# A change to a kernel

A Trainium2 kernel in raw Bass. Each change is traced through the code before it is run; then its result is given, and at the end why.

## The inputs

From the reference program:

~~~python
D_MODEL = 1024
BATCH = 1
SEQ = 1024
DEPTH = 2
DEC_BATCH = 8
DEC_SEQ = 1
PAST_LEN = 1024
PAGE_SIZE = 128
N_POOL_LAYERS = DEPTH // 2
N_ATTN_LAYERS = DEPTH - N_POOL_LAYERS
POOL_WINDOWS = (2, 4, 8, 16)
POOL_GROUP_W = D_MODEL // len(POOL_WINDOWS)
POOL_HIST = max(POOL_WINDOWS) - 1
D_FF = 2816
CONV_W = 3
ATTN_GROUPS = ((128, 1), (512, 4), (2048, 16))
N_GROUPS = len(ATTN_GROUPS)
HEADS_PER_GROUP = 8
HEAD_DIM = 64
ROT_DIM = HEAD_DIM // 4
ROPE_THETA = 500000.0
ATTN_BLOCK = 128
NORM_EPS = 1e-6
NEG_INF = -1e30
kernel_name = "yoco_pool_dilated_decoder_step"
_drawn_inputs = setup_inputs
def setup_inputs(seed: int = 0) -> dict:
    key = jax.random.key(seed)
    ks = jax.random.split(key, 22)
    f32 = jnp.float32
    def nrm(k, shape, s):
        return jax.random.normal(k, shape, f32) * s
    qkv_w = N_GROUPS * HEADS_PER_GROUP * HEAD_DIM
    out_w = HEADS_PER_GROUP * HEAD_DIM
    kv_shape = lambda win: (DEC_BATCH, min(win, PAST_LEN), 2, HEADS_PER_GROUP, HEAD_DIM)
    return {
        'x_prompt': nrm(ks[0], (BATCH, SEQ, D_MODEL), 1.0),
        'x_sample': nrm(ks[1], (DEC_BATCH, DEC_SEQ, D_MODEL), 1.0),
        'state_pool': nrm(ks[2], (N_POOL_LAYERS, DEC_BATCH, POOL_HIST, D_MODEL), 1.0),
        'state_conv': nrm(ks[3], (DEPTH, DEC_BATCH, CONV_W - 1, 2 * D_FF), 1.0),
        'cache_kv_w128': nrm(ks[4], kv_shape(ATTN_GROUPS[0][0]), 1.0),
        'cache_kv_w512': nrm(ks[5], kv_shape(ATTN_GROUPS[1][0]), 1.0),
        'cache_kv_w2048': nrm(ks[6], kv_shape(ATTN_GROUPS[2][0]), 1.0),
        'g_pool': 1.0 + nrm(ks[7], (N_POOL_LAYERS, D_MODEL), 0.05),
        'w_pool': nrm(ks[8], (N_POOL_LAYERS, len(POOL_WINDOWS), POOL_GROUP_W, POOL_GROUP_W), POOL_GROUP_W ** -0.5),
        'pool_scale': 1.0 + nrm(ks[9], (N_POOL_LAYERS, D_MODEL), 0.05),
        'g_ffn': 1.0 + nrm(ks[10], (DEPTH, D_MODEL), 0.05),
        'w_up': nrm(ks[11], (DEPTH, D_MODEL, 2 * D_FF), D_MODEL ** -0.5),
        'conv_w': nrm(ks[12], (DEPTH, CONV_W, 2 * D_FF), CONV_W ** -0.5),
        'conv_b': nrm(ks[13], (DEPTH, 2 * D_FF), 0.01),
        'w_down': nrm(ks[14], (DEPTH, D_FF, D_MODEL), D_FF ** -0.5),
        'g_kv': 1.0 + nrm(ks[15], (D_MODEL,), 0.05),
        'w_kv': nrm(ks[16], (D_MODEL, 2 * qkv_w), D_MODEL ** -0.5),
        'k_gain': 1.0 + nrm(ks[17], (HEAD_DIM,), 0.05),
        'g_attn': 1.0 + nrm(ks[18], (N_ATTN_LAYERS, D_MODEL), 0.05),
        'w_q': nrm(ks[19], (N_ATTN_LAYERS, D_MODEL, qkv_w), D_MODEL ** -0.5),
        'q_gain': 1.0 + nrm(ks[20], (N_ATTN_LAYERS, HEAD_DIM), 0.05),
        'w_o': nrm(ks[21], (N_ATTN_LAYERS, out_w, D_MODEL), out_w ** -0.5),
    }
def setup_inputs(seed=0):
    import zlib
    import numpy as np
    out = dict(_drawn_inputs(seed))
    spreads = {}
    factors = {'conv_b': 6.611, 'g_attn': 8.0, 'q_gain': 8.0}
    for name, (base, spread) in spreads.items():
        noise = np.random.default_rng([zlib.crc32(name.encode()), seed]).standard_normal(out[name].shape)
        drawn = base * np.exp(spread * noise) if base else spread * noise
        out[name] = jnp.asarray(drawn.astype(out[name].dtype))
    for name, factor in factors.items():
        out[name] = (out[name] * factor).astype(out[name].dtype)
    return out
~~~

## The kernel

This version passes the check below. Parts that the changes do not touch are left out, as marked.

~~~python
from contextlib import ExitStack
import numpy as np
import concourse.bass as bass
import concourse.mybir as mybir
P = 128
D = 1024
T = 1024
NS = 8
N = T + NS
NC = 3
NW = N // NC
KC = D // P
F = 2816
NF = F // P
NB = NF // 2
LAST = NB - 1
SLABS = 3 * NF
DEPTH = 2
# ... lines 19 to 25 stand in the diff
HD = 64
QW = HEADS * HD
DIL = (1, 4, 16)
HW = QW // 2
OW = QW + 2 * HEADS
SK = 129 + 129 + 65
EPS = 1e-6
NEG = -1e30
F32 = mybir.dt.float32
# ... lines 35 to 39 left out
G_POOL, G_SCALE, G_FFN, G_KV, G_ATTN = 0, KC, 2 * KC, 4 * KC, 5 * KC
def build(nc, a, o):
    with ExitStack() as ctx:
        def sem(name):
            return ctx.enter_context(nc.semaphore(name))
        def sb(name, shape, dt=F32, scope=ctx):
            return scope.enter_context(nc.sbuf_tensor(name, shape, dt))
        ps = ctx.enter_context(nc.psum_tensor("ps", [P, 8, 512], F32))
        x = sb("x", [P, KC, N])
# ... lines 49 to 62 stand in the diff
        rtok = sb("rtok", [P, 9])
        rtmp = sb("rtmp", [P, 4, 9])
        stage = sb("stage", [P, 3, 1024])
        r1 = ExitStack()
        xh = sb("xh", [P, KC, N], F32R, r1)
# ... lines 68 to 74 stand in the diff
        vA = sb("vA", [88, 3, P], F32, r1)
        vB = sb("vB", [88, P], F32, r1)
        vC = sb("vC", [48, P], F32, r1)
        r1.close()
        r1 = ExitStack()
        qt = sb("qt", [P, 2, QW], F32, r1)
        kvt = sb("kvt", [P, 4, 2 * QW], F32, r1)
        qT = sb("qT", [P, 2, QW], F32, r1)
        kT = sb("kT", [P, 3, QW], F32, r1)
        prob = sb("prob", [P, 2, 1024], F32, r1)
        probT = sb("probT", [P, 2, 1024], F32, r1)
        osb = sb("osb", [P, 3, OW], F32, r1)
        maskf = sb("maskf", [P, 3, P], F32, r1)
# ... lines 88 to 90 left out
        samp = sb("samp", [P, 84], F32, r1)
        r1.close()
        r1 = ExitStack()
# ... lines 94 to 99 left out
        sb("region1", [P, 2 * KC, N], F32, ctx)
        r2 = ExitStack()
        wh = sb("wh", [P, 3, 1024], F32R, r2)
        wl = sb("wl", [P, 3, 1024], F32R, r2)
        ua = sb("ua", [P, 2 + N], F32, r2)
        ub = sb("ub", [P, 2 + N], F32, r2)
        ca = sb("ca", [P, N], F32, r2)
        cb = sb("cb", [P, N], F32, r2)
        gh = sb("gh", [P, 2, N], F32R, r2)
        gl = sb("gl", [P, 2, N], F32R, r2)
# ... lines 110 to 117 stand in the diff
        wp1l = sb("wp1l", [P, KC, HW], F32R, r2)
        sb("over_w1", [P, 2048], F32, r2)
        wp0h = sb("wp0h", [P, KC, HW], F32R, r2)
        wp0l = sb("wp0l", [P, KC, HW], F32R, r2)
        sb("over_u", [P, 36], F32, r2)
        wp2h = sb("wp2h", [P, KC, HW], F32R, r2)
        wp2l = sb("wp2l", [P, KC, HW], F32R, r2)
        sb("over_g", [P, 32], F32, r2)
        kn = sb("kn", [P, 3, QW], F32, r2)
        rot = sb("rot", [P, 2, 9, 16], F32, r2)
# ... lines 128 to 131 left out
        r2 = ExitStack()
# ... lines 133 to 156 left out
        diag = kc[:, 0, :]
# ... lines 158 to 160 left out
        kvs = nc.dram_tensor("kvs", [GROUPS, N, 2, QW], F32, kind="Internal").ap()
        qs = nc.dram_tensor("qs", [GROUPS, N, QW], F32, kind="Internal").ap()
        os_ = nc.dram_tensor("os_", [GROUPS, T, OW], F32, kind="Internal").ap()
        in_id, in_ph, in_xs, in_v, in_ch = (sem(n) for n in ("in_id", "in_ph", "in_xs", "in_v", "in_ch"))
        in_x = [sem(f"in_x{i}") for i in range(4)]
        set0 = sem("set0")
        pro_pe = sem("pro_pe")
        pro_v = sem("pro_v")
        pro_a = sem("pro_a")
        vec = sem("vec")
# ... lines 171 to 184 stand in the diff
        tl_out = sem("tl_out")
        split_sq, split_acc = sem("split_sq"), sem("split_acc")
        split_hi, split_lo = sem("split_hi"), sem("split_lo")
        class Split:
            def __init__(self, n):
                self.sq = self.hi = self.lo = KC * n
                self.acc = (KC - 1) * n
        ffn_stage = [sem(f"ffn_stage{i}") for i in range(3)]
        ct_out = [sem(f"ct_out{i}") for i in range(2)]
        class Ffn:
            def __init__(self, L):
# ... lines 196 to 199 left out
                self.lo = sem(n + "lo")
# ... lines 201 to 215 left out
        split = [Split(0), Split(1), Split(2)]
        ffn = [Ffn(0), Ffn(1)]
# ... lines 218 to 257 left out
        def wait(e, s, v):
            if not isinstance(v, int) or v > 0:
                e.wait_ge(s, v)
        def bank3(s):
            return ps[:, 3 * s:3 * s + 3, 0:NW]
        def cols3(t):
            return t.rearrange("p (c n) -> p c n", c=NC)
        def group(pe, bank0, parts, pre=None):
            for i, (w, m) in enumerate(parts):
                if pre:
                    pre(i)
                for c in range(NC):
                    mm = pe.matmul(ps[:, bank0 + c, 0:NW], w, m[:, c * NW:(c + 1) * NW],
                                   start=(i == 0), stop=(i == len(parts) - 1))
            return mm
        def three(w_hi, w_lo, m_hi, m_lo):
            return [(w_hi, m_hi), (w_hi, m_lo), (w_lo, m_hi)]
        def act_split(act, S, d, gain):
            if d >= 3:
                act.wait_ge(split_acc, S.acc + d - 2)
            nc.scalar.activation(acc[:, :] if d == 0 else sq[:, d % 2, 0:N], x[:, d, :], ACT.Square).then_inc(split_sq, 1)
            if gain is None:
                nc.scalar.activation(xh[:, d, :], x[:, d, :], ACT.Copy).then_inc(split_hi, 1)
            else:
                nc.scalar.activation(xh[:, d, :], x[:, d, :], ACT.Copy,
                                     scale=gT[:, gain + d:gain + d + 1]).then_inc(split_hi, 1)
        def dve_split(v, S, d, gain):
            v.wait_ge(split_hi, S.hi + d + 1)
            if gain is None:
                nc.vector.tensor_tensor(xl[:, d, :], x[:, d, :], xh[:, d, :].bitcast(F32), ALU.subtract).then_inc(split_lo, 1)
            else:
                nc.vector.scalar_tensor_tensor(out=xl[:, d, :], in0=x[:, d, :], scalar=gT[:, gain + d:gain + d + 1],
                                               in1=xh[:, d, :].bitcast(F32), op0=ALU.mult,
                                               op1=ALU.subtract).then_inc(split_lo, 1)
        def pool_split(g, S):
            for d in range(1, KC):
                g.wait_ge(split_sq, S.sq + d + 1)
                if d >= 2:
                    g.wait_ge(split_acc, S.acc + d - 1)
                nc.gpsimd.tensor_tensor(acc[:, :], acc[:, :], sq[:, d % 2, 0:N], ALU.add).then_inc(split_acc, 1)
        CH = 16
        def sp_start(sp):
            sp.dma_start(ident[:, :], a["ident"]).then_inc(in_id, 16)
            for i in range(4):
# ... lines 302 to 307 stand in the diff
            sp.dma_start(vC[G_KV:G_KV + KC, :], a["g_kv"].rearrange("(c p) -> c p", p=P)).then_inc(in_v, 16)
# ... lines 309 to 383 stand in the diff
            v.wait_ge(s, n + 1)
            nc.vector.tensor_tensor(t, y, y, ALU.mult).then_inc(s, 1)
            v.wait_ge(s, n + 2)
            nc.vector.scalar_tensor_tensor(out=t, in0=t, scalar=-0.5, in1=m, op0=ALU.mult, op1=ALU.mult).then_inc(s, 1)
# ... lines 388 to 557 stand in the diff
            w = a["w_up"][L].rearrange("(k p) n -> p k n", p=P)
            return w[:, :, bass.ds(f * P + half * F, P)]
        def down_src(L, f):
            return a["w_down"][L][bass.ds(f * P, P), :]
        def sp_ffn(sp, L, S, begin):
            def load(n, slot, src, up):
                if isinstance(n, int) and n < 3:
                    begin(sp, n)
                else:
                    sp.wait_ge(S.hi, n - 2)
                    sp.wait_ge(S.lo, n - 2)
                dst = stage[:, slot, :]
                if up:
                    dst = dst.rearrange("p (k n) -> p k n", k=KC)
                sp.dma_start(dst, src).then_inc(ffn_stage[slot], 16)
# ... lines 573 to 590 left out
        def act_slab(act, S, j, k, free):
            act.wait_ge(ffn_stage[slot_of(k)], 32 * j + (S.stage + 16 * ((2 + k) // 3 + 1)))
            for s, v in free:
                wait(act, s, v)
            nc.scalar.activation(wh[:, slot_of(k), :], stage[:, slot_of(k), :], ACT.Copy).then_inc(S.hi, 1)
        def dve_slab(v, S, j, k):
            v.wait_ge(S.hi, 6 * j + 3 + k)
            nc.vector.tensor_tensor(wl[:, slot_of(k), :], stage[:, slot_of(k), :], wh[:, slot_of(k), :].bitcast(F32),
                                    ALU.subtract).then_inc(S.lo, 1)
        def pe_up(pe, S, slot, slab, sset, free, Sx=None):
            pe.wait_ge(S.lo, slab + 1)
            if free is not None:
                pe.wait_ge(*free)
            parts = []
# ... lines 605 to 607 left out
            def pre(i):
                if Sx is not None and i % 3 == 0:
                    pe.wait_ge(split_lo, Sx.lo + i // 3 + 1)
            group(pe, 3 * sset, parts, pre).then_inc(S.up, 1)
        def pe_down(pe, S, j, slots, slabs, baseA, baseB, after=None):
            pe.wait_ge(S.lo, slabs)
            pe.wait_ge(S.gl, 2 * j + 2)
            for d in range(KC):
                pe.wait_ge(*((S.A, baseA + d // 2) if d % 2 == 0 else (S.B, baseB + d // 2)))
                parts = []
# ... lines 618 to 621 left out
                group(pe, 3 * (d % 2), parts).then_inc(S.down, 1)
                if after is not None:
                    after(d)
        def pe_ffn(pe, L, S, Sx, freeA, after=None):
            pe_up(pe, S, 0, 0, 0, freeA, Sx)
            pe.wait_ge(split_acc, Sx.acc + KC - 1)
# ... lines 628 to 649 left out
        def pe_conv_tails(pe, S, some):
            pe.wait_ge(S.ut, 2 * NF)
# ... lines 652 to 657 left out
        def evac(v, S, u, up, sset, free):
            v.wait_ge(S.up, up)
            nc.vector.tensor_tensor(cols3(u[:, 2:2 + N]), bank3(sset), cols3(rb[:, :]), ALU.mult).then_inc(free, 1)
        def keep_tail(v, S, u, half, f, free, n):
            v.wait_ge(free, n)
            nc.vector.tensor_copy(utail[:, bass.ds(half * NF + f, 1), :].rearrange("p o c -> p (o c)"),
                                  u[:, T:2 + N]).then_inc(S.ut, 1)
        def conv_steps(v, L, S, f):
            def tap(c, u, half, t, own):
# ... lines 667 to 671 left out
                nc.vector.scalar_tensor_tensor(out=c[:, 0:T], in0=u[:, t:t + T], scalar=w, in1=c[:, 0:T],
                                               op0=ALU.mult, op1=ALU.add).then_inc(S.conv, 1)
# ... lines 674 to 676 left out
                nc.vector.scalar_tensor_tensor(out=c[:, T:N], in0=h, scalar=w, in1=c[:, T:N],
                                               op0=ALU.mult, op1=ALU.add).then_inc(S.conv, 1)
# ... lines 679 to 691 left out
        def dve_ffn_slab0(v, S):
            dve_slab(v, S, 0, -2)
        def dve_ffn(v, L, S, finish, meanwhile=None):
# ... lines 695 to 718 left out
            def body(j, last):
# ... lines 720 to 740 left out
                steps = conv_steps(v, L, S, 2 * j + 2)
# ... lines 742 to 753 left out
        def act_tap(act, L, S, f, c, u, half, free, n):
            act.wait_ge(free, n)
            wait(act, S.gl, f)
            nc.scalar.activation(c[:, :], u[:, 2:2 + N], ACT.Identity,
                                 bias=cbT[:, bass.ds(f + L * 2 * NF + half * NF, 1)],
                                 scale=cwT[:, bass.ds(f + (L * 3 + 2) * 2 * NF + half * NF, 1)]).then_inc(S.tap, 1)
# ... lines 760 to 766 left out
        def act_ffn_slab0(act, S, free):
            act_slab(act, S, 0, -2, free)
# ... lines 769 to 811 left out
        MT = [P] * 8 + [NS]
# ... lines 813 to 820 left out
        def sp_project(sp):
# ... lines 822 to 828 left out
            def load(m, g, free=False):
                src = pj_src(m % 12 // 4, m % 4 // 2, m % 2, g, m // 12)
# ... lines 831 to 833 left out
            def body(g, last):
                for u in range(3):
                    for t in range(9):
                        G = 27 * g + 9 * u + t
                        M = MT[t]
# ... lines 839 to 845 left out
                        dst = qs[bass.ds(g, 1), rows, :] if u == 2 else kvs[bass.ds(g, 1), rows, u, :]
# ... lines 847 to 880 left out
        def act_project(act):
# ... lines 882 to 886 left out
            def body(g, last):
                for u in range(3):
                    for t in range(9):
                        for m in pieces_at(u, t, last):
                            pj_piece(act, g, m, True)
                        M, G = MT[t], 27 * g + 9 * u + t
                        if u != 1:
# ... lines 894 to 897 left out
                            nc.scalar.activation(sq[0:M, 0, 0:QW], ps[0:M, t % 3, :], ACT.Square,
                                                 scale=rtok[0:M, t:t + 1]).then_inc(pj_sq, 1)
# ... lines 900 to 904 left out
        def dve_project(v):
# ... lines 906 to 911 left out
            def body(g, last):
                for u in range(3):
                    for t in range(9):
                        for m in pieces_at(u, t, last):
                            pj_piece(v, g, m, False)
                        M, G = MT[t], 27 * g + 9 * u + t
# ... lines 918 to 941 left out
        def pool_project(q):
# ... lines 943 to 945 left out
            with q.Fori(0, GROUPS) as g:
                for u in (0, 2):
                    for t in range(9):
# ... lines 949 to 951 left out
                        t1 = sq[0:M, 1, 0:2 * half].rearrange("p (h e) -> p h e", h=HEADS)
# ... lines 953 to 965 left out
        def pe_project(pe):
            order = [(t, h) for t in range(7) for h in range(2)] + [(7, 0), (8, 0), (7, 1), (8, 1)]
            def body(g, first):
                for u in range(3):
                    for t, h in order:
                        start = first and u == 0
                        M, G, tok = MT[t], 27 * g + 9 * u + t, slice(t * P, t * P + MT[t])
# ... lines 973 to 1025 left out
        WIN = (128, 512, T)
        KV_PARTS = [(g, r, min(P, N - r), name) for g, name in enumerate(("kv_w128", "kv_w512", "kv_w2048"))
# ... lines 1028 to 1205 left out
        def dve_attention(v):
# ... lines 1207 to 1216 left out
            def turned(s, k):
                v.wait_ge(at_tp, 2 * s + 1 + k)
                nc.vector.tensor_copy(kT[:, s % 3, :] if k else qT[:, s % 2, :], ps[:, 7, :]).then_inc(at_tc, 1)
            def maxima(i):
# ... lines 1221 to 1224 left out
                dst = osb[:, s % 3, QW + 4 * (i % 2):QW + 4 * (i % 2) + 4].rearrange("p (h b) -> p b h", b=2)
# ... lines 1226 to 1229 left out
            def outs(i):
                v.wait_ge(at_o, i + 1)
                src = ps[:, 6, :].rearrange("p (q o) -> p q o", q=2)
                dst = osb[:, i // 2 % 3, 256 * (i % 2):256 * (i % 2) + 256].rearrange("p (q o) -> p q o", q=2)
# ... lines 1234 to 1313 left out
        def act_attention(act):
            for i in range(NH + 2):
                if i < NH:
# ... lines 1317 to 1320 left out
                    src = scores_out(i)
# ... lines 1322 to 1367 left out
        def dve_merge(v):
            def first(t):
# ... lines 1370 to 1405 left out
            def lo(t):
# ... lines 1407 to 1467 left out
        def pe_merge(pe):
# ... lines 1469 to 1495 left out
            for d in range(KC):
                if d >= 2:
                    pe.wait_ge(wo_x, d - 1)
                parts = []
                for k in range(4):
                    parts += three(woh[:, k, d * P:(d + 1) * P], wol[:, k, d * P:(d + 1) * P], oTh[:, k, :], oTl[:, k, :])
                group(pe, 3 * (d % 2), parts).then_inc(wo_pe, 1)
        def pe_result(pe, d):
            added(ffn[1], d)(pe)
            if d == 0:
                pe.wait_ge(ffn[1].ct, NF // 2)
# ... lines 1507 to 1512 left out
        def copy_result(e, d, h):
# ... lines 1514 to 1516 left out
            dst, src = yst[:, d % 2, 4 * h:4 * h + 4, :].rearrange("p t n -> p (t n)"), ps[:, 6 + h, :]
            if h:
                nc.vector.tensor_copy(dst, src).then_inc(y_v, 1)
            else:
                nc.scalar.activation(dst, src, ACT.Copy).then_inc(y_a, 1)
# ... lines 1522 to 1530 left out
        def _(sp):
            sp_start(sp)
            def begin0(e, n):
                if n == 1:
                    sp_pool_tails(e)
                if n:
                    e.wait_ge(wp_l, 1)
# ... lines 1538 to 1548 left out
            sp.wait_ge(tl_out, 32)
# ... lines 1550 to 1564 left out
        def _(act):
# ... lines 1566 to 1568 left out
            act.wait_ge(ffn[0].gl, NF)
# ... lines 1570 to 1600 left out
        def _(v):
# ... lines 1602 to 1610 left out
                if d >= 5:
                    copy_result(e, d - 5, 1)
            dve_ffn(v, 1, ffn[1], finish)
            for d in range(3, KC):
                copy_result(v, d, 1)
            v.wait_ge(y_pe, KC + 1)
            nc.vector.tensor_copy(yss.rearrange("p (b n) -> p b n", b=2), ps[0:NS, 0:2, :]).then_inc(y_s, 1)
# ... lines 1618 to 1628 stand in the diff
    c, s = np.cos(ang), np.sin(ang)
    rot = np.stack([np.concatenate([c, c], 1), np.concatenate([-s, s], 1)]).astype(np.float32)
    rot = rot.reshape(2, 9, P, 16).transpose(2, 0, 1, 3)
    q, k = np.arange(P)[:, None], np.arange(P)[None, :]
    masks = np.zeros((P, 3, P), np.float32)
    masks[:, 0][k < q] = NEG
    masks[:, 1][k > q] = NEG
    masks[:, 2][(k > q) | (k // 64 != q // 64)] = NEG
    samp = np.zeros((P, 84), np.float32)
    for s in range(NS):
        for h in range(HEADS):
            samp[32 * (s % 4) + h, s % 4] = 1
            samp[s * HEADS + h, 4 + s] = 1
            samp[s * HEADS + h, 12 + h] = 1
            samp[s, 20 + s * HEADS + h] = 1
    diag = np.zeros((P, QW), np.float32)
# ... lines 1645 to 1651 stand in the diff
    "kv_w128_prompt": (1, 128, 2, HEADS, HD), "kv_w128_sample": (NS, 1, 2, HEADS, HD),
    "kv_w512_prompt": (1, 512, 2, HEADS, HD), "kv_w512_sample": (NS, 1, 2, HEADS, HD),
    "kv_w2048_prompt": (1, T, 2, HEADS, HD), "kv_w2048_sample": (NS, 1, 2, HEADS, HD),
}
def kernel(**inputs):
    import concourse.bacc as bacc
    from concourse.bass_utils import run_bass_kernel_spmd
    nc = bacc.Bacc("TRN2", target_bir_lowering=False, num_devices=1)
    arrays = {"in_" + name: np.ascontiguousarray(v) for name, v in {**inputs, **constants()}.items()}
# ... lines 1661 to 1666 left out
~~~

## The check

Each version is built for the chip and then run in the instruction-level simulator with its race detector on. The run must end, and the outputs must be finite and agree with the reference within bounds. A version can fail by a data race, a semaphore race, a deadlock, NaN or inf, wrong values, a read of memory that it has not written, or a refusal by the build. The simulator fills memory that was never written with NaN and refuses most reads of bytes that still belong to an earlier tile.

## Change 1, to the kernel above

~~~diff
--- before.py
+++ after.py
@@ -19,7 +19,7 @@
 HIST = 15
 TAIL = HIST + NS
 CT = 2 + NS
-PAD = 16
+BW = 144
 WINDOWS = (2, 4, 8, 16)
 GROUPS = 3
 HEADS = 8
@@ -49,14 +49,14 @@
         convh = sb("convh", [P, NF * 2, 32])
         rb = sb("rb", [P, N])
         acc = sb("acc", [P, N])
-        sq = sb("sq", [P, 2, PAD + N])
+        sq = sb("sq", [P, 2, 16 + N])
         ident = sb("ident", [P, P])
         ones = sb("ones", [P, P])
         cwT = sb("cwT", [P, DEPTH * 3 * 2 * NF])
         cbT = sb("cbT", [P, DEPTH * 2 * NF])
         gT = sb("gT", [P, 6 * KC])
         sel = sb("sel", [NS * HIST, 4, NS])
-        invc = sb("invc", [P, 4, PAD])
+        sdiag = sb("sdiag", [NS, 4, NS])
         hsum = sb("hsum", [P, KC, NS])
         utail = sb("utail", [P, 2 * NF, CT])
         ctm = sb("ctm", [CT, 2, 512])
@@ -68,7 +68,7 @@
         xl = sb("xl", [P, KC, N], F32R, r1)
         r1.close()
         r1 = ExitStack()
-        xin = sb("xin", [P, 8, D], F32, r1)
+        sb("over_xh", [P, KC, N], F32, r1)
         xsin = sb("xsin", [NS, D], F32, r1)
         phist = sb("phist", [NS * HIST, D], F32, r1)
         chin = sb("chin", [32, 2 * F], F32, r1)
@@ -110,8 +110,8 @@
         r2.close()
         r2 = ExitStack()
         sb("over_w", [P, 6, 1024], F32, r2)
-        xn = sb("xn", [P, KC, PAD + N], F32, r2)
-        swin = sb("swin", [P, 2, PAD + N], F32, r2)
+        xin = sb("xin", [P, 8, D], F32, r2)
+        band = sb("band", [P, 2, 4, BW], F32, r2)
         r2.close()
         r2 = ExitStack()
         wp1h = sb("wp1h", [P, KC, HW], F32R, r2)
@@ -171,14 +171,10 @@
         ssq = sem("ssq")
         rn = sem("rn")
         rn_a = sem("rn_a")
-        dg = sem("dg")
-        rb_pe = sem("rb_pe")
-        rb_v = sem("rb_v")
+        scl = sem("scl")
         wp_in, wp_h, wp_l = sem("wp_in"), sem("wp_h"), sem("wp_l")
-        xn_v = sem("xn_v")
-        tl_pe, tl_a = sem("tl_pe"), sem("tl_a")
-        win_v, win_p = sem("win_v"), sem("win_p")
-        dif = sem("dif")
+        tl_p, in_gb = sem("tl_p"), sem("in_gb")
+        bd, ds_pe, ds_v, ds_h, ds_l = sem("bd"), sem("ds_pe"), sem("ds_v"), sem("ds_h"), sem("ds_l")
         dif_h, dif_l = sem("dif_h"), sem("dif_l")
         pool_pe, pool_x = sem("pool_pe"), sem("pool_x")
         out_w = sem("out_w")
@@ -302,6 +298,7 @@
                 sp.dma_start(xin[:, 2 * i:2 * i + 2, :], a["x_prompt"][0, 2 * i * P:(2 * i + 2) * P, :].rearrange(
                     "(t p) d -> p t d", p=P)).then_inc(in_x[i], 16)
             sp.dma_start(xsin[:, :], a["x_sample"].rearrange("s o d -> (s o) d")).then_inc(in_xs, 16)
+            sp.dma_start(chin[:, :], a["state_conv"].rearrange("l s j f -> (l s j) f")).then_inc(in_ch, 16)
             for g0, n, src in ((G_POOL, KC, a["g_pool"]), (G_SCALE, KC, a["pool_scale"]), (G_FFN, 2 * KC, a["g_ffn"]),
                                (G_ATTN, KC, a["g_attn"])):
                 sp.dma_start(vC[g0:g0 + n, :], src.rearrange("l (c p) -> (l c) p", p=P)).then_inc(in_v, 16)
@@ -309,75 +306,59 @@
             sp.dma_start(vB[:, :], a["conv_b"].rearrange("l (c p) -> (l c) p", p=P)).then_inc(in_v, 16)
             sp.dma_start(vA[:, :, :], a["conv_w"].rearrange("l j (c p) -> (l j c) p", p=P).rearrange(
                 "(b q) p -> q b p", q=88)).then_inc(in_v, 16)
+            sp.dma_start(band[:, :, :, :], a["band"]).then_inc(in_ph, 16)
             sp.dma_start(sel[:, :, :], a["sel"]).then_inc(in_ph, 16)
-            sp.dma_start(invc[:, :, :], a["invc"]).then_inc(in_ph, 16)
+            sp.dma_start(sdiag[:, :, :], a["sdiag"]).then_inc(in_ph, 16)
             sp.dma_start(phist[:, :], a["state_pool"][0].rearrange("s h d -> (s h) d")).then_inc(in_ph, 16)
             sp.dma_start(stage[:, 1:3, :].rearrange("p s n -> p (s n)").rearrange("p (q e) -> p q e", e=256),
                          a["w_pool"][0].rearrange("g (k p) e -> p (g k) e", p=P)).then_inc(wp_in, 16)
-            sp.dma_start(chin[:, :], a["state_conv"].rearrange("l s j f -> (l s j) f")).then_inc(in_ch, 16)
+            sp.dma_start(acc[:, 0:D], a["g_pool"][0].partition_broadcast(P)).then_inc(in_gb, 16)
             sp.dma_start(o["pool_sample"][0, :, 0:HIST - 1, :], a["state_pool"][0, :, 1:HIST, :]).then_inc(out_w, 16)
             for L in range(DEPTH):
                 sp.dma_start(o["conv_sample"][L, :, 0, :], a["state_conv"][L, :, 1, :]).then_inc(out_w, 16)
         def sp_pool_tails(sp):
-            sp.wait_ge(tl_a, 2)
-            sp.dma_start(o["pool_prompt"][0, 0], acc[0:HIST, 0:D]).then_inc(tl_out, 16)
-            sp.dma_start(o["pool_sample"][0, :, HIST - 1, :], acc[HIST:TAIL, 0:D]).then_inc(tl_out, 16)
+            sp.wait_ge(tl_p, 2)
+            sp.dma_start(o["pool_prompt"][0, 0], rb[P - HIST:P, 0:D]).then_inc(tl_out, 16)
+            sp.dma_start(o["pool_sample"][0, :, HIST - 1, :], sq[0:NS, 1, 0:D]).then_inc(tl_out, 16)
         def pe_start(pe):
             pe.wait_ge(in_id, 16)
-            for g in range(22):
-                b = g % 8
+            for g in range(16):
                 if g >= 8:
                     pe.wait_ge(pro_v if g % 2 == 0 else pro_a, (g - 8) // 2 + 1)
-                if g < 16:
-                    pe.wait_ge(in_x[g // 4], 16)
-                    for i in range(4):
-                        d = 4 * (g % 2) + i
-                        mm = pe.transpose(ps[:, b, i * P:(i + 1) * P], xin[:, g // 2, d * P:(d + 1) * P], ident[:, :])
-                elif g == 16:
-                    pe.wait_ge(in_xs, 16)
-                    for d in range(KC):
-                        mm = pe.transpose(ps[:, b, d * NS:(d + 1) * NS], xsin[:, d * P:(d + 1) * P], ident[0:NS, 0:NS])
-                elif g == 17:
-                    pe.wait_ge(in_v, 16 * 7)
-                    pe.transpose(ps[:, b, 0:48], vC[:, :], ident[0:48, 0:48])
-                    pe.transpose(ps[:, b, 48:136], vB[:, :], ident[0:88, 0:88])
-                    for i in range(3):
-                        mm = pe.transpose(ps[:, b, 136 + 88 * i:224 + 88 * i], vA[:, i, :], ident[0:88, 0:88])
-                elif g == 18:
-                    pe.wait_ge(in_ph, 16 * 3)
-                    for d in range(KC):
-                        mm = pe.matmul(ps[:, b, d * NS:(d + 1) * NS], phist[:, d * P:(d + 1) * P], sel[:, d // 2, :],
-                                       start=True, stop=True)
-                else:
-                    if g == 19:
-                        pe.wait_ge(pro_v, 8)
-                        pe.wait_ge(pro_a, 8)
-                        pe.wait_ge(dg, 9)
-                        pe.wait_ge(set0, 2)
-                        for c in range(NC):
-                            mm = pe.matmul(ps[:, 5 + c, 0:NW], ones[:, :], acc[:, c * NW:(c + 1) * NW],
-                                           start=True, stop=True)
-                        mm.then_inc(rb_pe, 1)
-                        pe.wait_ge(in_ch, 16)
-                    if g == 21:
-                        pe.wait_ge(rb_v, 1)
-                    for i in range(CH * (g - 19), min(CH * (g - 18), 2 * NF)):
-                        c = i - CH * (g - 19)
-                        mm = pe.transpose(ps[:, b, 32 * c:32 * c + 32], chin[:, i * P:(i + 1) * P], ident[0:32, 0:32])
+                pe.wait_ge(in_x[g // 4], 16)
+                for i in range(4):
+                    d = 4 * (g % 2) + i
+                    mm = pe.transpose(ps[:, g % 8, i * P:(i + 1) * P], xin[:, g // 2, d * P:(d + 1) * P], ident[:, :])
+                mm.then_inc(pro_pe, 1)
+            pe.wait_ge(pro_v, 5)
+            pe.wait_ge(in_xs, 16)
+            for d in range(KC):
+                mm = pe.transpose(ps[:, 0, d * NS:(d + 1) * NS], xsin[:, d * P:(d + 1) * P], ident[0:NS, 0:NS])
+            mm.then_inc(pro_pe, 1)
+            pe.wait_ge(pro_a, 5)
+            pe.wait_ge(in_v, 16 * 7)
+            pe.transpose(ps[:, 1, 0:48], vC[:, :], ident[0:48, 0:48])
+            pe.transpose(ps[:, 1, 48:136], vB[:, :], ident[0:88, 0:88])
+            for i in range(3):
+                mm = pe.transpose(ps[:, 1, 136 + 88 * i:224 + 88 * i], vA[:, i, :], ident[0:88, 0:88])
+            mm.then_inc(pro_pe, 1)
+            pe.wait_ge(in_ch, 16)
+            for q in range(3):
+                pe.wait_ge(*((pro_v, 7) if q == 1 else (pro_a, 6 + q // 2)))
+                for i in range(CH * q, min(CH * (q + 1), 2 * NF)):
+                    c = i - CH * q
+                    mm = pe.transpose(ps[:, 3 + q, 32 * c:32 * c + 32], chin[:, i * P:(i + 1) * P], ident[0:32, 0:32])
                 mm.then_inc(pro_pe, 1)
         def pro_copy(g):
-            b = g % 8
             if g < 16:
                 return [(x[:, 4 * (g % 2):4 * (g % 2) + 4, (g // 2) * P:(g // 2 + 1) * P],
-                         ps[:, b, :].rearrange("p (i n) -> p i n", i=4))]
+                         ps[:, g % 8, :].rearrange("p (i n) -> p i n", i=4))]
             if g == 16:
-                return [(x[:, :, T:N], ps[:, b, 0:KC * NS].rearrange("p (i n) -> p i n", i=KC))]
+                return [(x[:, :, T:N], ps[:, 0, 0:KC * NS].rearrange("p (i n) -> p i n", i=KC))]
             if g == 17:
-                return [(gT[:, :], ps[:, b, 0:48]), (cbT[:, :], ps[:, b, 48:136]), (cwT[:, :], ps[:, b, 136:400])]
-            if g == 18:
-                return [(hsum[:, :, :], ps[:, b, 0:KC * NS].rearrange("p (i n) -> p i n", i=KC))]
-            i0, i1 = CH * (g - 19), min(CH * (g - 18), 2 * NF)
-            return [(convh[:, i0:i1, :], ps[:, b, 0:32 * (i1 - i0)].rearrange("p (i n) -> p i n", n=32))]
+                return [(gT[:, :], ps[:, 1, 0:48]), (cbT[:, :], ps[:, 1, 48:136]), (cwT[:, :], ps[:, 1, 136:400])]
+            i0, i1 = CH * (g - 18), min(CH * (g - 17), 2 * NF)
+            return [(convh[:, i0:i1, :], ps[:, 3 + g - 18, 0:32 * (i1 - i0)].rearrange("p (i n) -> p i n", n=32))]
         def newton(v, m, y, t, s, n, s_a, n_a):
             v.wait_ge(s_a, n_a)
             nc.vector.reciprocal(y, y).then_inc(s, 1)
@@ -388,170 +369,203 @@
             v.wait_ge(s, n + 3)
             nc.vector.scalar_tensor_tensor(out=y, in0=t, scalar=1.5, in1=y, op0=ALU.add, op1=ALU.mult).then_inc(s, 1)
             v.wait_ge(s, n + 4)
-        def dve_windows(v, c, buf, s, n, add):
-            cur = xn[:, c, :]
-            k, i = 1, 0
-            first = (n % 2)
-            while k < WINDOWS[c // 2]:
-                dst = buf[:, (first + i) % 2, :]
-                if i:
-                    v.wait_ge(s, n + i)
-                lo = 2 * k - 1
-                add(dst[:, lo:PAD + T], cur[:, lo:PAD + T], cur[:, lo - k:PAD + T - k]).then_inc(s, 1)
-                cur, k, i = dst, 2 * k, i + 1
-            return cur, n + i
-        def window_plan(par):
-            plan, n = {}, 0
-            for g in range(4):
-                steps = g + 1
-                plan[2 * g + par] = (n, (n + steps - 1) % 2, n + steps)
-                n += steps
-            return plan
-        PLAN = {**window_plan(0), **window_plan(1)}
+        def band_bank(c):
+            return 3 + 2 * (c % 2)
+        def mix_bank(d):
+            return 3 if d == KC - 1 else 0
+        def mixed(d):
+            return ps[:, mix_bank(d):mix_bank(d) + 3, 0:NW]
         def dve_start(v):
-            for g in range(0, 16, 2):
+            def stats(t0, t1, n, k):
+                v.wait_ge(ssq, t1)
+                nc.vector.tensor_scalar(rtmp[:, 0, t0:t1], rtmp[:, 3, t0:t1], 1.0 / D, EPS, ALU.mult, ALU.add).then_inc(rn, 1)
+                newton(v, rtmp[:, 0, t0:t1], rtok[:, t0:t1], rtmp[:, 2, t0:t1], rn, n + 1, rn_a, k)
+            def scaled(t):
+                v.wait_ge(pro_pe, 2 * t + 2)
+                nc.vector.tensor_scalar(xin[:, t, :], xin[:, t, :], rtok[:, t:t + 1], None, ALU.mult).then_inc(scl, 1)
+            def turned(g):
                 v.wait_ge(pro_pe, g + 1)
                 for dst, src in pro_copy(g):
                     nc.vector.tensor_copy(dst, src).then_inc(pro_v, 1)
+            for g in range(0, 12, 2):
+                turned(g)
+            stats(0, 4, 0, 1)
+            for t in range(2):
+                scaled(t)
+            turned(12)
+            scaled(2)
+            turned(14)
+            scaled(3)
+            stats(4, 9, 5, 2)
+            for t in range(4, 8):
+                scaled(t)
             v.wait_ge(pro_pe, 17)
-            for dst, src in pro_copy(16):
-                nc.vector.tensor_copy(dst, src).then_inc(pro_v, 1)
-            m, y, t = rtmp[:, 0, :], rtok[:, :], rtmp[:, 2, :]
-            v.wait_ge(ssq, 9)
-            nc.vector.tensor_scalar(m, rtmp[:, 3, :], 1.0 / D, EPS, ALU.mult, ALU.add).then_inc(rn, 1)
-            newton(v, m, y, t, rn, 1, rn_a, 1)
-            v.wait_ge(in_id, 16)
-            for i in range(8):
-                nc.vector.tensor_scalar(acc[:, i * P:(i + 1) * P], ident[:, :], rtok[:, i:i + 1], None,
-                                        ALU.mult).then_inc(dg, 1)
-            nc.vector.tensor_scalar(acc[:, T:N], ident[:, 0:NS], rtok[:, 8:9], None, ALU.mult).then_inc(dg, 1)
-            v.wait_ge(pro_pe, 19)
-            for dst, src in pro_copy(18):
-                nc.vector.tensor_copy(dst, src).then_inc(pro_v, 1)
-            v.wait_ge(rb_pe, 1)
-            nc.vector.tensor_copy(cols3(rb[:, :]), ps[:, 5:8, 0:NW]).then_inc(rb_v, 1)
-            v.wait_ge(rb_v, 1)
-            v.wait_ge(vec, 3)
-            v.wait_ge(pro_a, 8)
-            v.wait_ge(pro_v, 9)
-            for c in range(KC):
-                nc.vector.scalar_tensor_tensor(out=xn[:, c, PAD:], in0=x[:, c, :], scalar=gT[:, G_POOL + c:G_POOL + c + 1],
-                                               in1=rb[:, :], op0=ALU.mult, op1=ALU.mult).then_inc(xn_v, 1)
-            v.wait_ge(pro_pe, 21)
-            for dst, src in pro_copy(20):
-                nc.vector.tensor_copy(dst, src).then_inc(pro_v, 1)
-            v.wait_ge(set0, 2)
-            v.wait_ge(xn_v, KC)
+            nc.vector.tensor_scalar(xsin[:, :], xsin[:, :], rtok[0:NS, 8:9], None, ALU.mult).then_inc(scl, 1)
+            turned(16)
+            turned(19)
             v.wait_ge(wp_h, 1)
             nc.vector.tensor_tensor(wl[:, 1:3, :], stage[:, 1:3, :], wh[:, 1:3, :].bitcast(F32), ALU.subtract).then_inc(wp_l, 1)
-            dve_ffn_slab0(v, ffn[0])
-            def difference(c, i):
-                w, par = WINDOWS[c // 2], c % 2
-                n, last, done = PLAN[c]
-                s = (sq if par else swin)[:, last, :]
-                v.wait_ge(win_p if par else win_v, done)
-                nc.vector.tensor_tensor(s[:, PAD:2 * PAD], s[:, PAD:2 * PAD], invc[:, c // 2, :], ALU.mult).then_inc(dif, 1)
-                nc.vector.tensor_tensor(s[:, PAD + T:], hsum[:, c, :], xn[:, c, PAD + T:], ALU.add).then_inc(dif, 1)
-                nc.vector.scalar_tensor_tensor(out=s[:, 2 * PAD:PAD + T], in0=s[:, 2 * PAD:PAD + T], scalar=1.0 / w,
-                                               in1=xn[:, c, 2 * PAD:PAD + T], op0=ALU.mult,
-                                               op1=ALU.subtract).then_inc(dif, 1)
-                v.wait_ge(dif, 5 * i + 1)
-                nc.vector.tensor_tensor(s[:, PAD:2 * PAD], s[:, PAD:2 * PAD], xn[:, c, PAD:2 * PAD],
-                                        ALU.subtract).then_inc(dif, 1)
-                v.wait_ge(dif, 5 * i + 2)
-                nc.vector.scalar_tensor_tensor(out=s[:, PAD + T:], in0=s[:, PAD + T:], scalar=1.0 / w,
-                                               in1=xn[:, c, PAD + T:], op0=ALU.mult, op1=ALU.subtract).then_inc(dif, 1)
-            def tail(c, i):
-                last = PLAN[c][1]
-                v.wait_ge(dif_h, i + 1)
-                nc.vector.tensor_tensor(xl[:, c, :], (sq if c % 2 else swin)[:, last, PAD:], xh[:, c, :].bitcast(F32),
-                                        ALU.subtract).then_inc(dif_l, 1)
-            v.wait_ge(pro_v, 11)
-            for g in range(4):
-                if g:
-                    v.wait_ge(dif_l, 2 * g)
-                    v.wait_ge(dif_h, 2 * g)
-                dve_windows(v, 2 * g, swin, win_v, PLAN[2 * g][0],
-                            lambda d, p, q: nc.vector.tensor_tensor(d, p, q, ALU.add))
-                difference(2 * g, 2 * g)
-                difference(2 * g + 1, 2 * g + 1)
-                tail(2 * g, 2 * g)
-                tail(2 * g + 1, 2 * g + 1)
-            for d in range(KC):
+            def low(c):
+                v.wait_ge(bd, c + 1)
+                v.wait_ge(dif_h, c + 1)
+                b = band_bank(c)
+                nc.vector.scalar_tensor_tensor(
+                    out=xl[:, c, 0:T].rearrange("p (b n) -> p b n", b=2), in0=ps[:, b:b + 2, :],
+                    scalar=gT[:, G_POOL + c:G_POOL + c + 1],
+                    in1=xh[:, c, 0:T].bitcast(F32).rearrange("p (b n) -> p b n", b=2), op0=ALU.mult,
+                    op1=ALU.subtract).then_inc(dif_l, 1)
+            def samples():
+                v.wait_ge(ds_pe, 1)
+                nc.vector.tensor_tensor(hsum[:, :, :], ps[:, 7, 0:KC * NS].rearrange("p (c s) -> p c s", c=KC),
+                                        gT[:, G_POOL:G_POOL + KC].unsqueeze(2).to_broadcast([P, KC, NS]),
+                                        ALU.mult).then_inc(ds_v, 1)
+                v.wait_ge(ds_v, 1)
+                nc.vector.tensor_tensor(hsum[:, :, :], hsum[:, :, :],
+                                        ps[:, 7, KC * NS:2 * KC * NS].rearrange("p (c s) -> p c s", c=KC),
+                                        ALU.add).then_inc(ds_v, 1)
+                v.wait_ge(ds_h, 1)
+                nc.vector.tensor_tensor(xl[:, :, T:N], hsum[:, :, :], xh[:, :, T:N].bitcast(F32),
+                                        ALU.subtract).then_inc(ds_l, 1)
+            def add(d):
                 v.wait_ge(pool_pe, d + 1)
-                nc.vector.scalar_tensor_tensor(out=cols3(x[:, d, :]), in0=bank3(d % 2), scalar=gT[:, G_SCALE + d:G_SCALE + d + 1],
+                nc.vector.scalar_tensor_tensor(out=cols3(x[:, d, :]), in0=mixed(d), scalar=gT[:, G_SCALE + d:G_SCALE + d + 1],
                                                in1=cols3(x[:, d, :]), op0=ALU.mult, op1=ALU.add).then_inc(pool_x, 1)
-                if d % 2 == 1:
-                    dve_split(v, split[0], d - 1, G_FFN)
-                    dve_split(v, split[0], d, G_FFN)
+            v.wait_ge(vec, 3)
+            v.wait_ge(pro_v, 9)
+            v.wait_ge(pro_a, 8)
+            low(0)
+            low(1)
+            samples()
+            for c in range(2, KC):
+                low(c)
+                add(c - 2)
+                if c == 3:
+                    dve_ffn_slab0(v, ffn[0])
+                if c > 3:
+                    dve_split(v, split[0], c - 4, G_FFN)
+            for d in range(6, KC):
+                add(d)
+                dve_split(v, split[0], d - 2, G_FFN)
+            for d in range(6, KC):
+                dve_split(v, split[0], d, G_FFN)
         def pool_start(g):
-            nc.gpsimd.memset(xn[:, :, 0:PAD], 0.0).then_inc(set0, 1)
             nc.gpsimd.memset(ones[:, :], 1.0).then_inc(set0, 1)
             nc.gpsimd.memset(rtmp[:, 3, :], 1.0).then_inc(set0, 1)
-            g.wait_ge(xn_v, KC)
-            for i in range(4):
-                if i:
-                    g.wait_ge(dif_l, 2 * i)
-                dve_windows(g, 2 * i + 1, sq, win_p, PLAN[2 * i + 1][0],
-                            lambda d, p, q: nc.gpsimd.tensor_tensor(d, p, q, ALU.add))
+            g.wait_ge(in_gb, 16)
+            g.wait_ge(scl, 9)
+            g.wait_ge(ssq, 9)
+            nc.gpsimd.tensor_tensor(rb[:, 0:D], xin[:, 7, :], acc[:, 0:D], ALU.mult).then_inc(tl_p, 1)
+            nc.gpsimd.tensor_tensor(sq[0:NS, 1, 0:D], xsin[:, :], acc[0:NS, 0:D], ALU.mult).then_inc(tl_p, 1)
             pool_split(g, split[0])
         def act_start(act):
-            act.wait_ge(set0, 3)
+            def root(t0, t1, n):
+                act.wait_ge(rn, n)
+                nc.scalar.activation(rtok[:, t0:t1], rtmp[:, 0, t0:t1], ACT.Sqrt).then_inc(rn_a, 1)
+            def turned(g, s):
+                act.wait_ge(pro_pe, g + 1)
+                for dst, src in pro_copy(g):
+                    nc.scalar.activation(dst, src, ACT.Copy).then_inc(s, 1)
+            act.wait_ge(set0, 2)
             for t in range(8):
                 act.wait_ge(in_x[t // 2], 16)
                 wait(act, ssq, t)
                 nc.scalar.activation(sq[:, 0, 0:D], xin[:, t, :], ACT.Square, accum_out=rtmp[:, 3, t:t + 1]).then_inc(ssq, 1)
-                act.wait_ge(pro_pe, 2 * t + 2)
-                for dst, src in pro_copy(2 * t + 1):
-                    nc.scalar.activation(dst, src, ACT.Copy).then_inc(pro_a, 1)
+                turned(2 * t + 1, pro_a)
+                if t == 4:
+                    root(0, 4, 1)
             act.wait_ge(in_xs, 16)
             act.wait_ge(ssq, 8)
             nc.scalar.activation(sq[0:NS, 0, 0:D], xsin[:, :], ACT.Square, accum_out=rtmp[0:NS, 3, 8:9]).then_inc(ssq, 1)
-            act.wait_ge(rn, 1)
-            nc.scalar.activation(rtok[:, :], rtmp[:, 0, :], ACT.Sqrt).then_inc(rn_a, 1)
-            act.wait_ge(pro_pe, 18)
-            for dst, src in pro_copy(17):
-                nc.scalar.activation(dst, src, ACT.Copy).then_inc(vec, 1)
+            root(4, 9, 6)
+            turned(17, vec)
+            turned(18, pro_a)
+            turned(20, pro_a)
             act.wait_ge(wp_in, 16)
             nc.scalar.activation(wh[:, 1:3, :], stage[:, 1:3, :], ACT.Copy).then_inc(wp_h, 1)
-            act_ffn_slab0(act, ffn[0], [])
-            for g in (19, 21):
-                act.wait_ge(pro_pe, g + 1)
-                for dst, src in pro_copy(g):
-                    nc.scalar.activation(dst, src, ACT.Copy).then_inc(pro_a, 1)
-            for h in range(2):
-                act.wait_ge(tl_pe, h + 1)
-                nc.scalar.activation(acc[0:TAIL, h * 512:(h + 1) * 512], ps[0:TAIL, 6 + h, :], ACT.Copy).then_inc(tl_a, 1)
-            for c in range(KC):
-                act.wait_ge(dif, 5 * c + 5)
-                nc.scalar.activation(xh[:, c, :], (sq if c % 2 else swin)[:, PLAN[c][1], PAD:], ACT.Copy).then_inc(dif_h, 1)
-            act.wait_ge(tl_out, 32)
-            act.wait_ge(dif_l, KC)
-            for d in range(KC):
+            def high(c):
+                act.wait_ge(bd, c + 1)
+                b = band_bank(c)
+                nc.scalar.activation(xh[:, c, 0:T].rearrange("p (b n) -> p b n", b=2), ps[:, b:b + 2, :], ACT.Copy,
+                                     scale=gT[:, G_POOL + c:G_POOL + c + 1]).then_inc(dif_h, 1)
+            def split_x(d):
                 act.wait_ge(pool_x, d + 1)
                 act.wait_ge(pool_pe, 2 * (d // 2) + 2)
                 act_split(act, split[0], d, G_FFN)
+            act.wait_ge(vec, 3)
+            high(0)
+            high(1)
+            act.wait_ge(ds_v, 2)
+            nc.scalar.activation(xh[:, :, T:N], hsum[:, :, :], ACT.Copy).then_inc(ds_h, 1)
+            high(2)
+            act_ffn_slab0(act, ffn[0], [])
+            high(3)
+            high(4)
+            act.wait_ge(tl_out, 32)
+            for c in range(5, KC):
+                split_x(c - 5)
+                high(c)
+            for d in range(3, KC):
+                split_x(d)
         def pe_pool(pe):
-            pe.wait_ge(xn_v, KC)
-            pe.wait_ge(rb_v, 1)
-            for h in range(2):
-                for i in range(4):
-                    mm = pe.transpose(ps[0:TAIL, 6 + h, i * P:(i + 1) * P], xn[:, 4 * h + i, PAD + N - TAIL:], ident[:, :])
-                mm.then_inc(tl_pe, 1)
-            pe.wait_ge(wp_l, 1)
-            pe.wait_ge(pro_v, 11)
-            pe.wait_ge(pro_a, 10)
             pw, pwt = (t[:, 1:3, :].rearrange("p s n -> p (s n)") for t in (wh, wl))
-            for g in range(4):
+            def windows(c):
+                w, b = c // 2, band_bank(c)
+                halo = WINDOWS[w] - 1
+                if c == 0:
+                    pe.wait_ge(pro_a, 9)
+                    pe.wait_ge(pro_v, 10)
+                if c == 1:
+                    pe.wait_ge(pro_a, 10)
+                if c >= 2:
+                    pe.wait_ge(dif_h, c - 1)
+                    pe.wait_ge(dif_l, c - 1)
+                for t in range(8):
+                    if c == 0:
+                        pe.wait_ge(scl, t + 1)
+                    tok, k = xin[:, t, c * P:(c + 1) * P], 1 if t else 0
+                    at = t % 4 * P
+                    width = P if t in (3, 7) else P + halo
+                    mm = pe.matmul(ps[:, b + t // 4, at:at + width], tok, band[:, k, w, 0:width], start=(t == 0),
+                                   stop=(t in (3, 7)), skip_group_check=True)
+                    if t == 3:
+                        pe.matmul(ps[:, b + 1, 0:halo], tok, band[:, k, w, P:P + halo], start=True, stop=False,
+                                  skip_group_check=True)
+                mm.then_inc(bd, 1)
+            def samples():
+                pe.wait_ge(scl, 9)
+                pe.wait_ge(pro_a, 8)
+                for c in range(KC):
+                    pe.matmul(ps[:, 7, c * NS:(c + 1) * NS], xsin[:, c * P:(c + 1) * P], sdiag[:, c // 2, :],
+                              start=True, stop=True)
+                for c in range(KC):
+                    mm = pe.matmul(ps[:, 7, (KC + c) * NS:(KC + c + 1) * NS], phist[:, c * P:(c + 1) * P], sel[:, c // 2, :],
+                                   start=True, stop=True)
+                mm.then_inc(ds_pe, 1)
+            def mix(d):
+                g, e = d // 2, d % 2
                 pe.wait_ge(dif_l, 2 * g + 2)
-                for e in range(2):
-                    if g:
-                        pe.wait_ge(pool_x, 2 * g + e - 1)
-                    parts = []
-                    for k in range(2):
-                        at = (2 * g + k) * 256 + e * P
-                        parts += three(pw[:, at:at + P], pwt[:, at:at + P], xh[:, 2 * g + k, :], xl[:, 2 * g + k, :])
-                    group(pe, 3 * e, parts).then_inc(pool_pe, 1)
+                if d == 0:
+                    pe.wait_ge(wp_l, 1)
+                    pe.wait_ge(ds_l, 1)
+                    pe.wait_ge(vec, 3)
+                    pe.wait_ge(pro_v, 9)
+                wait(pe, pool_x, min(d, 6))
+                parts = []
+                for k in range(2):
+                    at = (2 * g + k) * 256 + e * P
+                    parts += three(pw[:, at:at + P], pwt[:, at:at + P], xh[:, 2 * g + k, :], xl[:, 2 * g + k, :])
+                if d == KC - 1:
+                    pe.wait_ge(dif_l, KC)
+                group(pe, mix_bank(d), parts).then_inc(pool_pe, 1)
+            pe.wait_ge(in_ph, 16 * 4)
+            windows(0)
+            windows(1)
+            samples()
+            for c in range(2, KC):
+                windows(c)
+                mix(c - 2)
+            mix(6)
+            mix(7)
         def slot_of(k):
             return (2 + k) % 3
         def up_src(L, half, f):
@@ -1618,11 +1632,17 @@
 def constants():
     ident = np.eye(P, dtype=np.float32)
     sel = np.zeros((NS * HIST, 4, NS), np.float32)
-    invc = np.empty((P, 4, PAD), np.float32)
+    sdiag = np.zeros((NS, 4, NS), np.float32)
+    band = np.zeros((P, 2, 4, BW), np.float32)
+    k, j = np.arange(P)[:, None], np.arange(BW)[None, :]
     for w, width in enumerate(WINDOWS):
         for s in range(NS):
-            sel[(s + 1) * HIST - (width - 1):(s + 1) * HIST, w, s] = 1
-        invc[:, w, :] = 1.0 / np.minimum(np.arange(PAD) + 1, width)
+            sel[(s + 1) * HIST - (width - 1):(s + 1) * HIST, w, s] = 1.0 / width
+            sdiag[s, w, s] = 1.0 / width - 1.0
+        inside = (k <= j) & (k > j - width)
+        for first in range(2):
+            count = np.minimum(j + 1, width) if first == 0 else width
+            band[:, first, w, :] = np.where(inside, 1.0 / count, 0.0) - (k == j)
     pos = np.minimum(np.arange(T + P), T).astype(np.float32)
     inv = (np.float32(500000.0) ** (-np.arange(0, 16, 2, dtype=np.float32) / np.float32(16))).astype(np.float32)
     ang = (pos[:, None] * inv[None, :]).astype(np.float32).astype(np.float64)
@@ -1645,7 +1665,7 @@
     for j in range(4):
         for h in range(HEADS):
             diag[32 * j + h, h * HD:(h + 1) * HD] = 1
-    return dict(ident=ident, sel=sel, invc=invc, rot=rot, masks=masks, samp=samp, diag=diag)
+    return dict(ident=ident, sel=sel, sdiag=sdiag, band=band, rot=rot, masks=masks, samp=samp, diag=diag)
 _OUTS = {
     "y_prompt": (1, T, D), "y_sample": (NS, 1, D), "pool_prompt": (1, 1, HIST, D), "pool_sample": (1, NS, HIST, D),
     "conv_prompt": (DEPTH, 1, 2, 2 * F), "conv_sample": (DEPTH, NS, 2, 2 * F),
~~~

### Trace

1. The hunks, in order.
 - Constants: `PAD` goes, `BW = 144` comes.
 - SBUF: `invc` becomes `sdiag`. `xin` leaves region 1, where `over_xh` [P, KC, N] takes its place in front of `xsin`, `phist`, `chin`, `vA`, `vB`, `vC`. Region 2's `xn`/`swin` become `xin`/`band`.
 - Semaphores: `dg`, `rb_*`, `xn_v`, `tl_pe`, `tl_a`, `win_*`, `dif` go. `scl`, `tl_p`, `in_gb`, `bd`, `ds_*` come.
 - `sp_start`: `chin` is loaded earlier; `band`, `sdiag` and a broadcast `g_pool` into `acc` are added. Tails now leave from `rb` and `sq`.
 - `pe_start`: 21 groups, banks g % 8, then 0, 1, 3, 4, 5.
 - `dve_start`, `pool_start`, `act_start`, `pe_pool`: windows become banded matmuls into banks 3-4 or 5-6, samples go into bank 7, mixes into banks 0-2 (the last into 3-5).
 - `constants()`: scaled `sel`, new `sdiag`, new `band`.

2. Space. The second region 2 scope was 24576 + 8·1048·4 + 2·1048·4 = 66496 bytes. It is now 24576 + 32768 + 2·4·144·4 = 61952, so it shrinks. Region 1's loading scope was 32768 + 4096 + 4096 + 22528 + 1536 + 512 + 512 = 66048, exactly `region1`'s 2·8·1032·4. With `over_xh` at 33024 it is 66304, which is 256 bytes more. So the last 256 bytes of `vC` lie over the start of `wh` slot 0. Is `vC` destroyed early? Slot 0 is written by `act_ffn_slab0`, which follows `turned(17, vec)` and its wait for `pro_pe` 18, after PE's transpose of `vC`. That overlap closes.

3. Start banks. Group 16 goes to bank 0 after `pro_v` 5 (group 8 copied). Group 17 goes to bank 1 after `pro_a` 5 (group 9). Groups 18, 19, 20 go to banks 3, 4, 5 after `pro_a` 6 (group 11), `pro_v` 7 (group 12), `pro_a` 7 (group 13). `pro_v` ends at 8 + 1 + 1 = 10, `pro_a` at 8 + 2 = 10, and `vec` at 3. These agree with the waits.

4. Statistics. `stats(0, 4, 0, 1)` takes `rn` to 5. ScalarE's `root(0, 4, 1)` sits at t == 4, needing groups up to 10, for which PE needs `pro_v` 2 and `pro_a` 1. `stats(4, 9, 5, 2)` makes `rn` 6, which `root(4, 9, 6)` expects. `scaled(t)` waits for both transposes of its tile and comes after the squares. No cycle appears, and each read of `rtok` follows a wait on `rn` or `rn_a`.

5. Accumulation in `windows`. At t = 0 the start flag clears bank b and writes columns 0 to P + halo. At t = 1 the halo columns add and the rest overwrite. The Trainium skill's PSUM page states this rule for matmuls without the first flag: add where the bit is set, overwrite where clear. At t = 3 the extra matmul opens bank b + 1 with `start=True` on 0:halo, and t = 4 adds there and overwrites the rest. The band values 1/count − identity give the window mean minus the token. The arithmetic closes.

6. Bank reuse. `windows(0)` waits `pro_a` 9 and `pro_v` 10 (banks 3, 4), and `windows(1)` waits `pro_a` 10 (bank 5). `windows(2)` waits `dif_h` 1 and `dif_l` 1, so both readers of banks 3-4 are done. Bank 7 is free at `pro_a` 8. `mix(0)` has `pro_v` 9 and `vec` 3. `mix(7)` in banks 3-5 waits `dif_l` 8. These close.

7. Progress of the mixed loop. DVE at c = 4: `low(4)`, `add(2)`, then `dve_split(0)` needs `split_hi` 1. ScalarE reaches `split_x(0)` after `high(4)`, with `pool_x` 1 and `pool_pe` 2 (`mix(1)` follows `windows(3)`). At c = 6, `split_x(2)` precedes no `high` that its `mix(3)` needs: `mix(3)` needs `dif_l` 4 and follows `windows(5)`. At the end `mix(6)` and `mix(7)` need `dif_l` 8 and `pool_x` 6, and `add(5)` follows `low(7)`. No deadlock.

8. Aliases of `xh`. `over_xh` covers `xh` exactly, so `high(c)` touches none of the loaded inputs. `xin`, now in region 2, is clear of `xh` and `xl`.

9. Aliases of `xl`. `xl` starts at region offset 33024, after `xh`. In the loading scope 33024 is where `xsin` starts. `xsin` is 33024 to 37120, and `xl[:, 0, 0:T]` is 33024 to 37120: the same bytes on partitions 0 to 7. `phist` is 37120 to 41216, and `xl[:, 1, 0:T]` is 37152 to 41248. Who still reads `xsin` and `phist` when DVE's `low` writes `xl`?
 PE's order is `windows(0)`, `windows(1)`, `samples()`. The last reads `xsin[:, c * P:(c + 1) * P]` and `phist[:, c * P:(c + 1) * P]` and signals with `ds_pe`. DVE's order is `low(0)`, `low(1)`, `samples()`, and only the last waits `ds_pe` 1.

10. Could another wait order it? `low(0)` has `vec` 3, `pro_v` 9, `pro_a` 8, `bd` 1, `dif_h` 1. `bd` 1 is incremented by the last matmul of `windows(0)`, and `dif_h` 1 by `high(0)`, which itself waits `bd` 1 and `vec` 3. None depends on `samples()`, which PE issues nine matmuls of `windows(1)` later. So DVE may write `xl[:, 0, 0:T]` before or while PE loads `xsin`. `low(1)` needs `bd` 2 and `dif_h` 2, again both before `samples()`, and it writes over `phist`. The suspicion holds on both buffers.

11. GpSimd reads `xsin` too: `nc.gpsimd.tensor_tensor(sq[0:NS, 1, 0:D], xsin[:, :], ...)` increments `tl_p` to 2. Its first consumer is `sp_pool_tails`, then `tl_out`, which ScalarE waits only after `high(4)`. `low(0)` and `low(1)` come ahead of that, so this read is unordered with the write as well.

12. Remaining aliases. `chin`, `vA` and `vB` are read only by `pe_start`, which precedes `windows(0)` on PE's in-order matmul queue, hence before `bd` 1. `acc` and `sq` are rewritten by the `split_x` calls only after `tl_out` 32. These close. New operands are legal: GpSimd touches only SBUF, and `low` takes one PSUM tensor and one SBUF tensor.

13. Weighing. Counts, banks, accumulation and progress all work out. The one fault is that `low(0)` and `low(1)` write over `xsin` and `phist` with nothing ordering them after PE's sample matmuls, or after GpSimd's tail product. The missing order is in the program itself, so a race detector should report it whatever the timing. Wrong sample values would be only a later symptom. The forecast is a data race in SBUF.

Verdict before the run: it fails with a data race (chance of passing: 5 in 100).

### Result

The version read memory that it had not written, or went out of bounds.

~~~text
RuntimeError: Attempt to read data for sbuf tensor xsin (id: 27) accessed memory that's potentially conflicting with
  - xl (line 46, 
~~~

## Trying a fix

Steps 9 to 11 found it. The message's xsin (id 27) and xl (line 46) are that pair; it is cut after line 46 and names no reader. `low(0)` must follow both readers: `ds_pe` 1 covers PE's sample matmuls, phist included, and `tl_p` 2 covers GpSimd's product.

~~~diff
--- before.py
+++ after.py
@@ -434,4 +434,6 @@
             v.wait_ge(pro_v, 9)
             v.wait_ge(pro_a, 8)
+            v.wait_ge(ds_pe, 1)
+            v.wait_ge(tl_p, 2)
             low(0)
             low(1)
~~~

Every write to `xl` in this phase now follows the last reads of `xsin` and `phist`. No cycle arises: PE reaches `samples()` without waiting for `low`, since only `windows(2)` needs `dif_l`, and GpSimd needs only `in_gb`, `scl` 9 and `ssq` 9. No count or space total changes. The remaining risk is a second fault in the large rewrite or in left-out lines, hidden so far by the early stop; a pass is likely. Chance of passing: 85 in 100.

The patched version passed the check.

The pass confirms that waits for both readers remove the fault; it was not run on a chip, and neither wait was tested alone. The patch cures the order, giving up the overlap of `low(0)` with `windows(1)` and `samples()`. Issuing `samples()` before `windows(0)` on PE, with both waits kept, could restore some of it; that order was not run. The forecast's "only `windows(2)` needs `dif_l`" is false: later `windows` calls and `mix` wait for it too, but all come after `samples()`.

## Why change 1 failed

The deciding rule comes from the stated check: most reads of bytes that by then belong to another tensor are refused. Which reader tripped it is not known.

Before the change, `xsin` was read only by early squares and transposes, and `phist` only by group 18, whose `pro_pe` 19 DVE awaited before any write to `xl`.

A chip would be exposed too: the Trainium skill's architecture page calls unsynchronised access to the same memory a real hazard, and sample operands could be replaced by `xl` values.

The trace in hindsight. Steps 9 to 11 reached the cause. Step 13 went wrong in the class. It wrote that "a race detector should report it whatever the timing" and never asked which check speaks first. The stated check also "refuses most reads of bytes that still belong to an earlier tile", so a late read of a load buffer could trip that refusal instead. The text of the check showed that possibility before the run, although it does not settle which detector reports first.

The conflict of `phist` with `low(1)` is real in the failing version by its offsets, but was not reported. In the patched version the wait for `ds_pe` 1 before `low(0)` orders it as well, since DVE issues `low(1)` afterwards.

Step 7 has a wrong index. ScalarE's loop calls `split_x(c - 5)`, so `split_x(2)` stands at c = 7, not c = 6. Its `mix(3)` follows `windows(5)` and needs `dif_l` 4, so the conclusion of no deadlock stands.

To carry over. When a change moves later reads onto load buffers that share bytes with a work tensor, compute each buffer's offset and check that every overlapping write is ordered, directly or through other waits, after the last read on every engine. If the two are different tensors, expect that the simulator may report a read of another tensor's bytes instead of a race.
